# A change to a kernel

A Trainium2 kernel in raw Bass. Each change is traced through the code before it is run; then its result is given, and at the end why.

## The inputs

From the reference program:

~~~python
D_MODEL = 1024
BATCH = 1
SEQ = 512
DEPTH = 1
GRID_W = 64
CTX_LEN = 256
NA_HEADS = 8
NA_HEAD_DIM = 64
NA_WIDTH = NA_HEADS * NA_HEAD_DIM
NA_KH = 8
NA_KW = 16
NA_QB_W = 16
NA_KB_W = NA_QB_W + NA_KW
NA_NCB = GRID_W // NA_QB_W
HG_HEADS = 4
HG_DK = 128
HG_WIDTH = HG_HEADS * HG_DK
HG_CHUNK = 64
MIX_WIDTH = NA_WIDTH + HG_WIDTH
IN_COLS = 3 * NA_WIDTH + 5 * HG_WIDTH
PEER_HEADS = 8
PEER_NKEYS = 128
PEER_EXPERTS = PEER_NKEYS * PEER_NKEYS
PEER_TOPK = 16
PEER_DQ = 256
PEER_BLOCK = 128
N_MOD = 6
EPS = 1e-6
DEPTH_2 = 2
N_MEM = 256
HEAD_DIM = 64
N_MEM_HEADS = 4
MEM_WIDTH = N_MEM_HEADS * HEAD_DIM
CONV_WIDTH = D_MODEL - MEM_WIDTH
CONV_K = 3
N_Q_HEADS = CONV_WIDTH // HEAD_DIM
N_KV_HEADS = 4
GROUP = N_Q_HEADS // N_KV_HEADS
Q_WIDTH = N_Q_HEADS * HEAD_DIM
KV_WIDTH = N_KV_HEADS * HEAD_DIM
A_PROJ = 3 * CONV_WIDTH + MEM_WIDTH
B_PROJ = Q_WIDTH + MEM_WIDTH
WINDOW = 128
BLOCK = 128
REL_BUCKETS = 32
REL_MAX_DIST = 128
N_A = DEPTH_2 // 2
N_B = DEPTH_2 - N_A
def setup_inputs(seed=0):
    out = dict(first_inputs(seed))
    for name, value in second_inputs(seed + 1).items():
        if name != "x":
            out[name + "_2"] = value
    return out
def setup_inputs(seed=0):
    import zlib
    import numpy as np
    out = dict(_drawn_inputs(seed))
    spreads = {}
    factors = {'b_mod': 3.397,
     'norm1': 3.205,
     'na_rpb': 8.0,
     'hg_lb': 3.259,
     'hg_norm': 4.134,
     'kv_norm_2': 6.553,
     'b_sinks_2': 8.0,
     'mem_norm_2': 8.0}
    for name, (base, spread) in spreads.items():
        noise = np.random.default_rng([zlib.crc32(name.encode()), seed]).standard_normal(out[name].shape)
        drawn = base * np.exp(spread * noise) if base else spread * noise
        out[name] = jnp.asarray(drawn.astype(out[name].dtype))
    for name, factor in factors.items():
        out[name] = (out[name] * factor).astype(out[name].dtype)
    return out
~~~

## The kernel

This version passes the check below. Parts that the changes do not touch are left out, as marked.

~~~python
from contextlib import ExitStack
import numpy as np
import concourse.bass as bass
from concourse import mybir
from concourse.alu_op_type import AluOpType as ALU
ACT = mybir.ActivationFunctionType
AX = mybir.AxisListType
F32 = mybir.dt.float32
F32R = mybir.dt.float32r
U32 = mybir.dt.uint32
ds = bass.ds
P = 128
# ... lines 13 to 50 left out
        self.before, self.per, self.turn, self.done = self.done, per, i * per + self.done, 0
# ... lines 52 to 54 left out
def program(nc, io, out):
# ... lines 56 to 161 left out
                        act.wait_ge(norm_meaned, n + 1)
                        act.activation(rstd[:, 0:N], rstd[:, 0:N], ACT.Sqrt).then_inc(norm_rooted, 1)
                        for dst, gain, shift in outs:
                            for k in range(KC):
                                done += 1
                                if shift is not None:
                                    act.wait_ge(norm_scaled, done)
                                    act.activation(dst[:, k, :], dst[:, k, :], ACT.Identity, bias=shift(k))
                @block.tensor
                def _(pe):
                    for n, (src, N, outs) in enumerate(parts, base):
                        for k in range(KC):
                            if k % 4 == 0:
                                pe.wait_ge(norm_squared, 2 * n + k // 4 + 1)
                            if n > base and k == 0:
                                pe.wait_ge(norm_meaned, n)
                            mm = pe.matmul(ps[:, 0, 0:N], ones[:, :], sq[:, k, 0:N], start=k == 0, stop=k == KC - 1)
                        mm.then_inc(norm_summed, 1)
                @block.vector
                def _(dve):
                    link = Chain(dve, norm_chain)
                    link.done = norms["chain"]
                    for n, (src, N, outs) in enumerate(parts, base):
                        dve.wait_ge(norm_summed, n + 1)
                        dve.tensor_scalar(rstd[:, 0:N], ps[:, 0, 0:N], 1.0 / D, eps[n - base], ALU.mult, ALU.add).then_inc(norm_meaned, 1)
                        dve.wait_ge(norm_rooted, n + 1)
                        link(dve.reciprocal(rstd[:, 0:N], rstd[:, 0:N]))
                        for dst, gain, shift in outs:
                            for k in range(KC):
                                dve.scalar_tensor_tensor(dst[:, k, :], src[:, k, :], gain(k), rstd[:, 0:N], ALU.mult, ALU.mult).then_inc(norm_scaled, 1)
        norms["parts"] += len(parts)
        norms["chain"] += len(parts)
        norms["scaled"] += KC * sum(len(outs) for _, _, outs in parts)
    att_scored, att_logit_ready, att_exp_ready, att_prob_ready, att_turned, att_pT_ready, att_weighted = [
        sem(f"att_{x}") for x in ("scored", "logit_ready", "exp_ready", "prob_ready", "turned", "pT_ready", "weighted")]
    att_units = [1]
    class Attention:
        def __init__(self, name, local, units, depth):
            self.units, self.n, self.depth, self.lag = units, len(units), depth, depth - 1
            width = max(keys_of(u) for u in units)
            self.s = sb(f"{name}_s", [P, depth, width], on=local)
            self.pT = sb(f"{name}_pT", [P, 2, width], on=local)
            self.small = sb(f"{name}_small", [P, depth, 8], on=local)
            self.before = att_units[0]
        def at(self, i):
            return self.before + self.n * i
        def end(self, turns):
            att_units[0] += self.n * turns
    def col(a, u, j):
        return a.small[:, u % a.depth, j:j + 1]
    def score_bank(a, u):
        b, per = 4 // a.depth * (u % a.depth), 4 // a.depth
        return ps[:, b:b + per, :].rearrange("p b n -> p (b n)")
    def turn_bank(a, u):
        banks = ps[:, 4:6, :] if a.depth == 2 else ps[:, 4 + u % 2:5 + u % 2, :]
        return banks.rearrange("p b n -> p (b n)")
    def keys_of(unit):
        return sum(w for _, w in unit["k"])
    def att_score(pe, a, i, u):
        pe.wait_ge(att_logit_ready, a.at(i) + max(u - a.lag, 0))
        at = 0
        for seg, w in a.units[u]["k"]:
            mm = pe.matmul(score_bank(a, u)[:, at:at + w], a.units[u]["q"], seg, start=True, stop=True)
            at += w
        mm.then_inc(att_scored, 1)
    def att_turn(pe, a, i, u):
        pe.wait_ge(att_prob_ready, a.at(i) + u + 1)
        pe.wait_ge(att_pT_ready, a.at(i) + (u if a.depth == 2 else max(u - 1, 0)))
        for b in range(keys_of(a.units[u]) // P):
            mm = pe.transpose(turn_bank(a, u)[:, b * P:(b + 1) * P], a.s[:, u % a.depth, b * P:(b + 1) * P], ident[:, :])
        mm.then_inc(att_turned, 1)
    def att_weigh(pe, a, i, u, before):
        unit = a.units[u]
        pe.wait_ge(att_pT_ready, a.at(i) + u + 1)
        before(u)
        for b, v in enumerate(unit["v"]):
            mm = pe.matmul(unit["out"], v, a.pT[:, u % 2, b * P:(b + 1) * P], start=b == 0, stop=b == len(unit["v"]) - 1)
        mm.then_inc(att_weighted, 1)
    def att_pe(pe, a, i, before, fresh=lambda u: None, between=lambda u: None):
        for u in range(a.n + a.lag + 1):
# ... lines 242 to 252 stand in the diff
        unit = a.units[u]
        dve.wait_ge(att_scored, a.at(i) + u + 1)
        dve.wait_ge(att_turned, a.at(i) + max(u - a.lag, 0))
        dve.nop(nofuse=True)
        at, start = 0, -BIG if unit["sink"] is None else unit["sink"]
        for j, (seg, w) in enumerate(unit["k"]):
            bias = zeros[:, 0:w] if unit["bias"][j] is None else unit["bias"][j]
            last = dve.tensor_tensor_reduce(a.s[:, u % a.depth, at:at + w], score_bank(a, u)[:, at:at + w], bias,
                                            1.0, start, ALU.add, ALU.max, col(a, u, 4 + j))
            at += w
        link(last)
        dve.tensor_scalar(col(a, u, 0), col(a, u, 4), col(a, u, 3 + len(unit["k"])), -1.0, ALU.max, ALU.mult).then_inc(att_logit_ready, 1)
    def att_probs(dve, a, i, u, link):
        n = keys_of(a.units[u])
        dve.wait_ge(att_exp_ready, a.at(i) + u + 1)
        if a.units[u]["sink"] is not None:
            link(dve.tensor_tensor(col(a, u, 1), col(a, u, 1), col(a, u, 2), ALU.add))
        link(dve.reciprocal(col(a, u, 3), col(a, u, 1)))
# ... lines 271 to 279 stand in the diff
        for u in range(a.n + a.lag):
            if u < a.n:
                n = keys_of(a.units[u])
                act.wait_ge(att_logit_ready, a.at(i) + u + 1)
                if a.units[u]["sink"] is not None:
                    act.activation(col(a, u, 2), a.units[u]["sink"], ACT.Exp, bias=col(a, u, 0))
                act.activation(a.s[:, u % a.depth, 0:n], a.s[:, u % a.depth, 0:n], ACT.Exp, bias=col(a, u, 0),
                               accum_out=col(a, u, 1)).then_inc(att_exp_ready, 1)
            if u >= a.lag:
                v = u - a.lag
                n = keys_of(a.units[v])
                act.wait_ge(att_turned, a.at(i) + v + 1)
                act.wait_ge(att_weighted, a.at(i) + max(v - 1, 0))
                act.activation(a.pT[:, v % 2, 0:n], turn_bank(a, v)[:, 0:n],
                               ACT.Copy).then_inc(att_pT_ready, 1)
                after(v)
    def no_wait(u):
        pass
    def gain(v, at):
        return lambda k: v[:, at + k:at + k + 1]
    def weights(w, c0, n=P):
        return w.rearrange("(k p) n -> p k n", p=P)[:, :, ds(c0, n)]
    rpb_scr = nc.dram_tensor("rpb_scr", [NA_H * NDR, P], F32, kind="Internal")
    rel_scr = nc.dram_tensor("rel_scr", [SWA_H, 3 * P], F32, kind="Internal")
    swa_bias = sb("swa_bias", [P, SWA_H, 2 * P])
    sinks = sb("sinks", [P, SWA_H])
    lb = sb("lb", [P, 2, 2, HG_H])
    ctx_mem = ExitStack()
    with ctx_mem:
        ctxT = sb("ctxT", [P, KC, L], on=ctx_mem)
        rstds = sb("rstds", [P, T + L + MEM], on=ctx_mem)
        na_stack = ctx_mem.enter_context(ExitStack())
        na_bias = sb("na_bias", [P, NA_H, 16, GRID_W], on=na_stack)
        with ExitStack() as local:
            tok = [half.rearrange("p (t k) n -> p t (k n)", t=TT)[:, t, :] for half in (hT[:, :, :], yT[:, :, :]) for t in range(TT)]
            rows = sb("rows", [P, 2, P], on=local)
            cT = sb("cT", [P, KC, 2], on=local)
            mod_rows = sb("mod_rows", [2, 6 * D], on=local)
            SQ = 4
            sq = sb("setup_sq", [P, SQ, T], on=local)
            rpb = sb("rpb", [NA_H * NDR, NDC], on=local)
            rpbT = sb("rpbT", [NDC, NA_H * NDR], on=local)
            spread = sb("spread", [NDC, P], on=local)
            inbucket = sb("inbucket", [BUCKETS, 3 * P], on=local)
            relb = sb("relb", [BUCKETS, SWA_H], on=local)
            wide = sb("wide", [NA_H * NDR, P], on=local)
            far = sb("far", [SWA_H, 3 * P], on=local)
            farmask = sb("farmask", [SWA_H, 3 * P], on=local)
            sink1 = sb("sink1", [1, SWA_H], on=local)
            consts_in, rows_in, rpb_in = sem("consts_in"), sem("rows_in"), sem("rpb_in")
            tok_in = [sem(f"tok_in{n}") for n in range(TT + 2 * LT)]
            rows_turned, silu_ready = sem("rows_turned"), sem("silu_ready")
            x_turned, x_ready, x_squared, x_added = sem("x_turned"), sem("x_ready"), sem("x_squared"), sem("x_added")
            x_meaned, x_rooted, mod_turned = sem("x_meaned"), sem("x_rooted"), sem("mod_turned")
            rpb_turned, rpb_ready, rpb_spread, bias_ready = sem("rpb_turned"), sem("rpb_ready"), sem("rpb_spread"), sem("bias_ready")
            scr_written, bias_in = sem("scr_written"), sem("bias_in")
            na_zero, setup_v, cT_ready = sem("na_zero"), sem("setup_v"), sem("cT_ready")
            MS = 3
            modw = wring[:, :].rearrange("p (s k n) -> p s k n", s=MS, k=KC)
            sum_bank = [ps[:, 4, :], ps[:, 5, 0:L], ps[:, 6, 0:MEM]]
            mod_bank = [ps[0:2, u, 0:2 * P] for u in range(MS)]
            ends = [KC, KC + KC // 2, 2 * KC]
            rstd_of = [rstds[:, 0:T], rstds[:, T:T + L], rstds[:, T + L:]]
            groups = [(0, k) for k in range(KC)] + [(TT, k) for k in range(0, KC, 2)] + [(TT + LT, k) for k in range(0, KC, 2)]
            def in_group(t0, k):
                return xT[:, k, :] if t0 == 0 else (ctxT if t0 == TT else memT)[:, k:k + 2, :].rearrange("p k n -> p (k n)")
            with nc.Block() as block:
                @block.sync
                def _(sp):
                    for dst, name in ((ident, "ident"), (spread, "spread"), (inbucket, "inbucket"), (farmask, "farmask"), (ones, "ones")):
                        sp.dma_start(dst[:, :], io["const_" + name]).then_inc(consts_in, 16)
                    for at, names, where in ((0, ("c", "c_ctx", "b_mod", "norm1", "norm2", "norm_f", "hg_norm", "hg_lb"), ROWS_A),
                                             (1, ("norm_mix", "norm_ffn", "kv_norm", "mem_norm", "final", "conv"), ROWS_B)):
                        for name in names:
                            n = io[name].shape[0]
                            sp.dma_start(rows[where[name]:where[name] + n, at, :], io[name]).then_inc(rows_in, 16)
                    for n in range(TT + 2 * LT):
                        src, r = ((io["x"], n) if n < TT else (io["ctx"], n - TT) if n < TT + LT else (io["mem"], n - TT - LT))
                        sp.dma_start(tok[n], src[r * P:(r + 1) * P, :]).then_inc(tok_in[n], 16)
                    with sp.Fori(0, 6 * KC // 2 // MS) as i:
# ... lines 360 to 494 left out
        with ExitStack() as local:
# ... lines 496 to 514 left out
            U = a.n // 2
            STAGED = 5
            with nc.Block() as block:
                @block.sync
                def _(sp):
                    sp.dma_start(colmask[:, :], io["const_colmask"]).then_inc(mask_in, 16)
                    with sp.Fori(0, PAIRS) as i:
                        for u in range(3):
                            load_weights(sp, u, i, (wslot[:, u, :, :], weights(io["w_in"], i * P + u * NA_H * DH)))
                @block.tensor
                def _(pe):
                    def project_rows(r, u):
                        pe.wait_ge(staged, STAGED * r + (u + STAGED))
                        weights_in(pe, u, r)
                        for k in range(KC):
                            mm = pe.matmul(ps[:, 7, :], wslot[:, u, k, :], hT[:, k, :], start=k == 0, stop=k == KC - 1)
                        mm.then_inc(mm_done[0] if u == 0 else k_done, 1)
                    def project_ctx(r):
                        pe.wait_ge(staged, STAGED * r + (2 + STAGED))
                        weights_in(pe, 2, r)
                        for c in range(LT):
                            for k in range(KC):
                                pe.matmul(ps[:, 7, L + c * P:L + (c + 1) * P], ctxT[:, k, c * P:(c + 1) * P], wslot[:, 2, k, :], start=k == 0, stop=k == KC - 1)
                        for k in range(KC):
                            mm = pe.matmul(ps[:, 7, 0:L], wslot[:, 1, k, :], ctxT[:, k, :], start=k == 0, stop=k == KC - 1)
                        mm.then_inc(mm_done[1], 1)
                    def project_v(r):
                        pe.wait_ge(staged, STAGED * r + (4 + STAGED))
                        for t in range(TT):
                            for k in range(KC):
                                mm = pe.matmul(ps[:, 7, t * P:(t + 1) * P], hT[:, k, t * P:(t + 1) * P], wslot[:, 2, k, :], start=k == 0, stop=k == KC - 1)
                        mm.then_inc(mm_done[2], 1)
                    def turn(i, more):
                        def accumulator_free(u):
                            if u % U == 0:
                                pe.wait_ge(pair_out, 2 * i + (u // U + 1))
                        def fresh(u):
                            if u % U == 0:
                                pe.wait_ge(staged, STAGED * 2 * i + STAGED * (u // U + 2))
                        def between(u):
                            r, step = 2 * i + (u // U + 1), u % U
                            if u < U or (more and u < 2 * U):
                                if step == 1:
                                    project_rows(r, 0)
                                elif step == 2:
                                    project_rows(r, 1)
                                elif step == 4:
                                    project_ctx(r)
                                elif step == 6:
                                    project_v(r)
                        att_pe(pe, a, i, accumulator_free, fresh, between)
                    pe.sem_inc(staged, STAGED)
                    pe.sem_inc(pair_out, 1)
                    project_rows(0, 0)
                    project_rows(0, 1)
                    project_ctx(0)
                    project_v(0)
                    with pe.Fori(0, TURNS - 1) as i:
                        turn(i, True)
                    turn(TURNS - 1, False)
                @block.scalar
                def _(act):
                    def stage_q(r, par):
                        act.wait_ge(mm_done[0], turns[0] + r + 1)
                        act.activation(qT[:, par, :], ps[:, 7, :], ACT.Copy, scale=DH ** -0.5).then_inc(staged, 1)
                    def stage_k(r, par):
                        act.wait_ge(k_done, r + 1)
                        act.activation(kT[:, par, 0:T], ps[:, 7, :], ACT.Copy).then_inc(staged, 1)
                    def stage_ctx(r, par):
                        act.wait_ge(mm_done[1], turns[1] + r + 1)
                        act.activation(kT[:, par, T:T + L], ps[:, 7, 0:L], ACT.Copy).then_inc(staged, 1)
                        act.activation(v[:, par, TT:TT + LT, :].rearrange("p t n -> p (t n)"), ps[:, 7, L:2 * L], ACT.Copy).then_inc(staged, 1)
                    def stage_v(r, par):
                        act.wait_ge(mm_done[2], turns[2] + r + 1)
                        act.activation(v[:, par, 0:TT, :].rearrange("p t n -> p (t n)"), ps[:, 7, :], ACT.Copy).then_inc(staged, 1)
                    def turn(i, more):
                        def pair_done(par):
                            act.wait_ge(att_weighted, a.at(i) + U * (par + 1))
                            act.activation(yT[:, ds(2 * i + par, 1), :].rearrange("p a t -> p (a t)"), ps[:, 6, :], ACT.Copy).then_inc(pair_out, 1)
                        def after(u):
                            r, par, step = 2 * i + (u // U + 1), (u // U + 1) % 2, u % U
# ... lines 596 to 608 stand in the diff
                    stage_q(0, 0)
                    stage_k(0, 0)
                    stage_ctx(0, 0)
                    stage_v(0, 0)
                    with act.Fori(0, TURNS - 1) as i:
                        turn(i, True)
                    turn(TURNS - 1, False)
                @block.vector
                def _(dve):
                    link = Chain(dve, na_v)
                    def window(r, par):
                        link(dve.tensor_tensor(bias[:, par, :, :].rearrange("p h (r c) -> p (h r) c", c=GRID_W)[:, :, ::-1],
                                               na_bias[:, ds(2 * r, 2), :, :].rearrange("p h r c -> p (h r) c"),
                                               colmask[:, :].unsqueeze(1).broadcast_to([P, 32, GRID_W]), ALU.add))
                    def turn(i, more):
                        def between(u):
                            if u % U == 2 and (u < U or more):
                                window(2 * i + (u // U + 1), (u // U + 1) % 2)
                        att_dve(dve, a, i, link, zeros, between)
                    dve.wait_ge(mask_in, 16)
                    link(dve.memset(zeros[:, :], 0.0))
                    window(0, 0)
                    with dve.Fori(0, TURNS - 1) as i:
                        link.loop(i, att_links(a) + 2)
                        turn(i, True)
                    link.end(TURNS - 1)
                    turn(TURNS - 1, False)
            end_ring(3, PAIRS)
            a.end(TURNS)
        na_stack.close()
        with ExitStack() as local:
            pairs = sb("hg_pairs", [P, 2, LEVELS + 1, CH], on=local)
            go = sb("hg_go", [P, 2, T], on=local)
            q = sb("hg_q", [P, T], on=local)
            gate = sb("hg_gate", [P, T], on=local)
            v = sb("hg_v", [P, TT + LT, P], on=local)
            f = sb("hg_f", [P, 2, T + L], on=local)
            key = sb("hg_key", [P, 2, T + L], on=local)
            b = sb("hg_b", [P, 2, T + L], on=local)
            cut = sb("hg_cut", [P, LEVELS, T], on=local)
            kd = sb("hg_kd", [P, T + L], on=local)
            eb = sb("hg_eb", [P, 2, T], on=local)
            qe = sb("hg_qe", [P, 2, T], on=local)
            kdT = sb("hg_kdT", [P, TT + LT, P], on=local)
            masked = sb("hg_masked", [P, 2, LEVELS + 1, CH], on=local)
            at_ = sb("hg_at", [P, 2, NCH, CH], on=local)
            state = sb("hg_state", [P, 2, NCH, P], on=local)
            cur = sb("hg_cur", [P, 5], on=local)
            sq = sb("hg_sq", [P, T], on=local)
            next_q = sb("hg_next_q", [P, T], on=local)
            next_f = sb("hg_next_f", [P, 2, T + L], on=local)
            next_v = sb("hg_next_v", [P, TT + LT, P], on=local)
            next_g = sb("hg_next_g", [P, T], on=local)
            consts_in, hg_v, lb_ready = sem("hg_consts_in"), sem("hg_chain"), sem("hg_lb_ready")
            HG_LINKS = 1 + 1 + 1 + 2 * (1 + (NCH - 2) + NCH) + 2
            staged, v_copied, gates, logs, args, exps, cuts = sem("hg_staged"), sem("hg_v_copied"), sem("hg_gates"), sem("hg_logs"), sem("hg_args"), sem("hg_exps"), sem("hg_cuts")
            multiplied, masked_ready, kd_ready, turned, kdT_ready, states_summed = (sem("hg_multiplied"), sem("hg_masked_ready"), sem("hg_kd_ready"),
                                                                           sem("hg_turned"), sem("hg_kdT_ready"), sem("hg_states_summed"))
            states_ready, read_out, squared, summed, meaned, rooted, head_done = (sem("hg_states_ready"), sem("hg_read_out"), sem("hg_squared"), sem("hg_summed"),
                                                                       sem("hg_meaned"), sem("hg_rooted"), sem("hg_head_done"))
            COL0 = 3 * NA_H * DH
            HW = HG_H * DK
            order = [list(range(NCH)), list(range(NCH))[::-1]]
            last_of = [lambda c: c * CH + CH - 1, lambda c: c * CH]
            def halves(x, n, d):
                half = CH >> (n + 1)
                y = x.rearrange("p (b e j) -> p b e j", e=2, j=half)
                lo, hi = y[:, :, 0, :], y[:, :, 1, :]
                return (hi, lo, lo[:, :, half - 1:half]) if d == 0 else (lo, hi, hi[:, :, 0:1])
            with nc.Block() as block:
                @block.sync
                def _(sp):
                    sp.dma_start(pairs[:, :, :, :].rearrange("p a l t -> p (a l t)"), io["const_pairs"]).then_inc(consts_in, 16)
                    sp.dma_start(go[:, :, :].rearrange("p a t -> p (a t)"), io["const_go"]).then_inc(consts_in, 16)
                    with sp.Fori(0, HG_H) as i:
                        for u in (0, 1, 3, 4, 2):
                            load_weights(sp, u, i, (wslot[:, u, :, :], weights(io["w_in"], i * DK + (COL0 + u * HW))))
                STAGED = 8
                @block.tensor
                def _(pe):
# ... lines 689 to 1314 left out
    def feed_forward(name, layer):
# ... lines 1316 to 1322 left out
        with ExitStack() as local:
# ... lines 1324 to 1330 left out
            with nc.Block() as block:
# ... lines 1332 to 1356 left out
                def _(act):
# ... lines 1358 to 1360 left out
                    for kind, f0, n, b, count in stages:
                        def turn(i, last):
# ... lines 1363 to 1372 left out
                            elif not last:
# ... lines 1374 to 1656 left out
~~~

## The check

Each version is built for the chip and then run in the instruction-level simulator with its race detector on. The run must end, and the outputs must be finite and agree with the reference within bounds. A version can fail by a data race, a semaphore race, a deadlock, NaN or inf, wrong values, a read of memory that it has not written, or a refusal by the build. The simulator fills memory that was never written with NaN and refuses most reads of bytes that still belong to an earlier tile. The race detector takes semaphore waits and drains, with what follows from them, as order. Queue order serves between TensorE's matmuls and transposes, except in the row-tile case below; on another engine it does not order a compute instruction's write after an earlier compute instruction's read, whatever the distance. It also counts as data races, when nothing orders them, two engines on one PSUM bank and 32-partition quadrant, reads included; two matmuls from different row tiles of one tiling mode into one bank and quadrant; and two Pool instructions in which different Q7 cores both read or both write the same 16 partitions, the cores being counted from each operand's start partition. A wait on an engine's compute instruction covers its earlier compute instructions. Most reads of SBUF or PSUM bytes last written under another tensor's name are refused, padding included.

## Change 1, to the kernel above

~~~diff
--- before.py
+++ after.py
@@ -242,11 +242,11 @@
             if u < a.n:
                 fresh(u)
                 att_score(pe, a, i, u)
-            if a.lag <= u < a.n + a.lag:
-                att_turn(pe, a, i, u - a.lag)
             if u > a.lag:
                 att_weigh(pe, a, i, u - a.lag - 1, before)
             between(u)
+            if a.lag <= u < a.n + a.lag:
+                att_turn(pe, a, i, u - a.lag)
     def att_links(a):
         return sum(2 + (x["sink"] is not None) for x in a.units)
     def att_logits(dve, a, i, u, link, zeros):
@@ -271,9 +271,11 @@
         dve.tensor_scalar(a.s[:, u % a.depth, 0:n], a.s[:, u % a.depth, 0:n], col(a, u, 3), None, ALU.mult).then_inc(att_prob_ready, 1)
     def att_dve(dve, a, i, link, zeros, between=lambda u: None):
         for u in range(a.n + 1):
+            if a.depth == 2 and u >= 1:
+                att_probs(dve, a, i, u - 1, link)
             if u < a.n:
                 att_logits(dve, a, i, u, link, zeros)
-            if u >= 1:
+            if a.depth > 2 and u >= 1:
                 att_probs(dve, a, i, u - 1, link)
             between(u)
     def att_act(act, a, i, after=lambda v: None):
@@ -596,13 +598,13 @@
                             if u == U:
                                 pair_done(0)
                             if u < U or more:
-                                if step == 1:
+                                if step == 0:
                                     stage_q(r, par)
-                                elif step == 2:
+                                elif step == 1:
                                     stage_k(r, par)
-                                elif step == 4:
+                                elif step == 3:
                                     stage_ctx(r, par)
-                                elif step == 6:
+                                elif step == 5:
                                     stage_v(r, par)
                         att_act(act, a, i, after)
                         pair_done(1)
~~~

### Trace

1. Hunks in order.
 - `att_pe`: `att_turn(u - a.lag)` moves behind `att_weigh(u - a.lag - 1)` and `between(u)`. It touches banks 4-5 and the semaphores `att_turned`, `att_prob_ready`, `att_pT_ready`.
 - `att_dve`: at depth 2, `att_probs(u-1)` now precedes `att_logits(u)`; deeper attentions keep their order. It touches `a.s`, `a.small` and the chain.
 - Neighbourhood `after`: the staging steps 1, 2, 4, 6 become 0, 1, 3, 5. They touch bank 7, `qT`, `kT`, `v`, `staged`.

2. Which depth does the neighbourhood attention have? Its constructor is left out. In the passing code `between(2)` runs `project_rows(r, 1)`, which needs `stage_q` from `after(1)`. At lag 3 that sits behind ACT's exp of unit 4, whose score PE has not issued on trip 2. So lag is 1 and depth 2. Step 6 requires U of at least 7; U = 8, n = 16 serves for numbers.

3. Does projecting before the turn deadlock? First trips, r = 1, where `staged` holds 5 from `pe.sem_inc` plus 5 from r = 0.
 - PE trip 1: score 1, `project_rows(1,0)` (wait 5·1+5 = 10, met), turn 0.
 - ACT trip 1: exp 1, copy pT 0, `after(0)` = `stage_q`, giving 11.
 - PE trip 2: score 2, weigh 0 (copy 0 done), `project_rows(1,1)` waiting for 11, turn 1.
 - ACT trip 2: copy pT 1, `stage_k`, giving 12.
 With the old step 1, `stage_q` would stand behind copy pT 1, which needs turn 1, itself now behind the wait for 11. The third hunk removes that cycle.

4. The later stages: PE trip 4 runs `project_ctx`, waiting for 12, met at ACT trip 2. ACT trip 4, `after(3)`, stages twice, giving 14. PE trip 6 runs `project_v`, waiting for 14; ACT `after(5)` gives 15. `fresh(8)` waits for 0+5·3 = 15: met.

5. Middle trip, u = 9. PE issues score 9, weigh 7, `project_rows(2,0)` (wait 15, met), turn 8. ACT copies pT 8, then `after(8)` runs `pair_done(0)`, which needs weigh 7, already issued, and then `stage_q`. Weigh 8 on trip 10 waits in `accumulator_free(8)` for `pair_out` = 2; initial 1 plus this pair gives 2. No cycle.

6. Can earlier staging overwrite live operands? `stage_q(2, 0)` at `after(8)` writes `qT` half 0, read by scores 0-7. ACT has already waited for logits through unit 9, which follow those scores. `v` half 0 is written at `after(11)`, after `pair_done(0)` waited for weigh 7. For half 1, `pair_done(1)` of the preceding turn waits for all 16 weighings. Bank 7 alternates by `staged` and the `mm_done`/`k_done` waits, so PE and ACT do not meet there.

7. DVE reversal. Trip u waits for exp u-1, which depends on logits u-1 from the trip before. Logits u then waits for `att_turned` through u-2, as `max(u - a.lag, 0)` counts. Turn u-2 is on PE trip u-1 and needs probabilities u-2, from DVE trip u-1. No circle. Slots: probabilities u-1 touch slot (u-1)%2, logits u the other. Chain increments per unit remain two plus sink, so `att_links` still holds; the Chain body is left out.

8. Does the missing old adjacency expose a same-engine race? The Trainium skill's Vector page says that queue order does not make a same-engine read-after-write safe. `reciprocal` is still linked before the multiply by `col(a, u, 3)`, and `link(last)` still precedes the negated maximum. `window` at u = 10 rewrites bias half 0 after the links of logits 8 and later, covering readers 0-7.

9. Turn and weigh. Turn v waits for copy v-1, so banks 4-5 are read out first; copy v waits for weigh v-2, protecting `pT`. The Trainium skill's PSUM page demands ordering by bank and quadrant, which these waits give. Last trips: u = 16 does weigh 14 then turn 15, u = 17 weigh 15; `between` projects nothing. Next turn's `fresh(0)` needs staging from `after(13)`: done.

10. Deeper attentions also get the new PE order. At lag 3, weigh u-4 needs copy u-4 from ACT trip u-1, whose turn was PE trip u-1; that closes. Their `att_pe` calls are left out; a `between` callback needing `after(u - lag)` would hang, but no printed line shows such a wait.

11. The riskiest new wait is `project_rows(r, 1)` before turn 1; `if step == 0: stage_q(r, par)` satisfies it one ACT trip earlier. The printed lines point to a pass, with the hidden calls leaving a deadlock as the remaining risk.

Verdict before the run: it passes the check (chance of passing: 73 in 100).

### Result

The version passed the check.

## Why change 1 passed

A near version deadlocked:

~~~text
DeadlockException: Deadlock detected!
simulate(): machine quiescent with 5 timeline(s) still parked — deadlock:
  Core 0: PE waits for ACT, ACT waits for PE.
  The program has branches, so an instruction said to be still to come may never run.
  Core 0: PE is stuck at I-795 (EventSemaphore, just before kernel.py:532): na_staged (Sem170) is 10 and must be >= 11. ACT I-1610 (Activation, kernel.py:581) would add 1, but comes 2 instructions after I-1607, where ACT is stuck; 14 more instructions would add to it.
[cut]
~~~

From that version to this one:

~~~diff
--- before.py
+++ after.py
@@ -599,11 +599,11 @@
                                 pair_done(0)
                             if u < U or more:
-                                if step == 1:
+                                if step == 0:
                                     stage_q(r, par)
-                                elif step == 2:
+                                elif step == 1:
                                     stage_k(r, par)
-                                elif step == 4:
+                                elif step == 3:
                                     stage_ctx(r, par)
-                                elif step == 6:
+                                elif step == 5:
                                     stage_v(r, par)
                         att_act(act, a, i, after)
~~~

The place most likely to break is the wait in `project_rows(r, 1)`, reached from `between(u)` at step 2. After the `att_pe` hunk, `between(u)` runs before `att_turn(pe, a, i, u - a.lag)`, so PE at u = 2 waits for `staged` before it issues turn 1.

For r = 1 that wait is `STAGED * r + (u + STAGED)` = 5 + 6 = 11. The semaphore holds 10: 5 from `pe.sem_inc(staged, STAGED)` and 5 from the r = 0 staging. The eleventh increment is `stage_q(1, 1)`.

In the near version `stage_q` stood at step 1, in `after(1)`, behind the copy of pT 1. That copy waits with `act.wait_ge(att_turned, a.at(i) + v + 1)` for turn 1, which PE had not issued. The message agrees with this circle: `na_staged (Sem170) is 10 and must be >= 11`, the ACT Activation that would add 1 coming 2 instructions after the point where ACT is stuck. That ACT is stuck at the copy of pT 1 is likely; the printed part does not say.

`if step == 0:` puts `stage_q` in `after(0)`, behind turn 0 instead of turn 1, and PE issues turn 0 on trip 1. The increments to 12, 14 and 15 also come ahead of the waits that need them; for r = 1 they would have done so at the old steps 2, 4 and 6 too, so the move of `stage_q` is the one that removes the deadlock. The deciding rule comes from the code: each engine issues in order, so a wait may not stand ahead of what its producer needs.

On a chip. No chip run of this version is shown, and a pass in the simulator leaves that open.

The trace in hindsight. The forecast was right. Step 3 decided it: it found the wait for 11, the cycle that step 1 would leave, and the hunk that removes it. Step 4's values 12, 14 and 15 agree with the code, as does step 5's `pair_out` of 2.

Step 2 inferred depth 2 and took 16 units with the constructor left out; the message, PE waiting at 10 for 11, fits that. Step 7 rested on the left-out Chain body, and step 10 on the left-out calls of the deeper attentions; the pass settles both doubts for the simulator.

To carry over. When a callback containing a wait is moved ahead of an instruction on one engine, check for each trip whether the increment it needs sits, on the other engine, behind a wait for that very instruction.
